# A change to a kernel

A Trainium2 kernel in Tile. Each change is traced through the code before it is run; then its result is given, and at the end why.

## The inputs

From the reference program:

~~~python
D_MODEL = 1024
BATCH = 1
SEQ = 512
DEPTH = 2
CTX_LEN = 256
GRID_W = 64
HEAD_DIM = 64
D_MIX = D_MODEL
N_GROUPS = 4
GROUP_W = D_MIX // N_GROUPS
EPS = 1e-6
ROPE_BASE = 10000.0
SWA_HEADS = GROUP_W // HEAD_DIM
SWA_KV_HEADS = SWA_HEADS // 2
SWA_WINDOW = 128
SWA_BLOCK = 128
SWA_Q = SWA_HEADS * HEAD_DIM
SWA_KV = SWA_KV_HEADS * HEAD_DIM
SWA_COLS = SWA_Q + 2 * SWA_KV
RET_HEADS = GROUP_W // HEAD_DIM
RET_W = RET_HEADS * HEAD_DIM
RET_CHUNK = 128
RET_EPS = 1e-5
RET_COLS = 4 * RET_W
RWKV_HEADS = GROUP_W // HEAD_DIM
RWKV_W = RWKV_HEADS * HEAD_DIM
RWKV_DECAY_LORA = 64
RWKV_A_LORA = 64
RWKV_GATE_LORA = 128
RWKV_EPS = 64e-5
RWKV_COLS = 3 * RWKV_W + RWKV_DECAY_LORA + RWKV_A_LORA + RWKV_GATE_LORA
MLA_HEADS = GROUP_W // HEAD_DIM
MLA_Q_LORA = 256
MLA_KV_LORA = 128
MLA_NOPE = 64
MLA_ROPE = 32
MLA_V = HEAD_DIM
MLA_QK = MLA_NOPE + MLA_ROPE
MLA_BLOCK = 128
MLA_COLS = MLA_Q_LORA + MLA_KV_LORA + MLA_ROPE
N_IN = SWA_COLS + RET_COLS + RWKV_COLS + MLA_COLS
~~~

The reference program's inputs, by name, type and shape:

~~~text
x: float32 [1, 512, 1024]
c: float32 [1, 1024]
ctx: float32 [1, 256, 1024]
c_ctx: float32 [1024]
ada_w: float32 [2, 1024, 6144]
ada_b: float32 [2, 6144]
pre_mix_g: float32 [2, 1024]
post_mix_g: float32 [2, 1024]
pre_mlp_g: float32 [2, 1024]
post_mlp_g: float32 [2, 1024]
w_in: float32 [2, 1024, 2976]
w_out: float32 [2, 1024, 1024]
swa_sink: float32 [2, 4]
ret_gn_g: float32 [2, 256]
rwkv_mu: float32 [2, 1024]
rwkv_w0: float32 [2, 2, 256]
rwkv_w_up: float32 [2, 2, 64, 256]
rwkv_a0: float32 [2, 2, 256]
rwkv_a_up: float32 [2, 2, 64, 256]
rwkv_g_up: float32 [2, 128, 256]
rwkv_kk: float32 [2, 256]
rwkv_ka: float32 [2, 256]
rwkv_rk: float32 [2, 4, 64]
rwkv_gn_g: float32 [2, 256]
mla_q_norm_g: float32 [2, 256]
mla_w_uq: float32 [2, 256, 384]
mla_kv_norm_g: float32 [2, 128]
mla_w_ukv: float32 [2, 128, 512]
mlp_w1: float32 [2, 1024, 4096]
mlp_w2: float32 [2, 4096, 1024]
~~~

## The kernel

This version passes the check below. Parts that the changes do not touch are left out, as marked.

~~~python
from contextlib import ExitStack
from itertools import chain
import numpy as np
import concourse.bass as bass
import concourse.tile as tile
from concourse import mybir
F32 = mybir.dt.float32
F32R = mybir.dt.float32r
BF16 = mybir.dt.bfloat16
AF = mybir.ActivationFunctionType
ALU = mybir.AluOpType
AX = mybir.AxisListType
PSUM = bass.MemoryType.PSUM
DRAM = bass.MemoryType.DRAM
DM = 1024
TC, TL, T = 256, 512, 768
EPS = 1e-6
C_DEC = float(np.exp(-0.5))
MLA_SCALE = 96.0 ** -0.5
CTX = (0, 256)
LAT = (256, 512)
SWA_Q, SWA_K, SWA_V = 0, 2, 3
RET_Q, RET_K, RET_V, RET_G = 4, 6, 8, 10
RW_R, RW_K, RW_V, RW_WD, RW_GD = 12, 14, 16, 18, 19
ML_Q, ML_KV = 20, 22
PRM = [("pre_mix_g", 8), ("pre_mlp_g", 8), ("ret_gn_g", 2), ("rwkv_mu", 8), ("rwkv_a0", 4), ("rwkv_kk", 2),
       ("rwkv_ka", 2), ("rwkv_rk", 2), ("rwkv_gn_g", 2), ("mla_q_norm_g", 2), ("mla_kv_norm_g", 1)]
def const_arrays():
    f = np.float32
    p = np.arange(128)
    same = (p[:, None] // 64) == (p[None, :] // 64)
# ... lines 32 to 42 left out
    L = 1
# ... lines 44 to 46 left out
        up, dn = blk & lo_s & ~lo_t, blk & ~lo_s & lo_t
# ... lines 48 to 65 left out
    def rope(n_tok, d_rot):
        d_ax = d_rot // 2
        inv = (f(10000.0) ** (-np.arange(0, d_ax, 2, dtype=f) / f(d_ax))).astype(f)
        tok = np.arange(n_tok)
        pos = np.stack([tok // 64, tok % 64], 0).astype(f)
        d = np.arange(d_rot)
        ax, half, fr = d // d_ax, (d // (d_ax // 2)) % 2, d % (d_ax // 2)
        ang = (pos[ax] * inv[fr][:, None]).astype(f)
        return np.cos(ang).astype(f), (np.sin(ang) * np.where(half == 0, -1, 1)[:, None]).astype(f)
# ... lines 75 to 89 left out
    return off, {"c_cst": cst, "c_ropea": np.ascontiguousarray(ropea), "c_roped": np.ascontiguousarray(roped),
                 "c_ret": np.ascontiguousarray(ret.reshape(2, 128, 512).astype(f)), "c_mask": np.ascontiguousarray(mk.astype(ml_dtypes.bfloat16))}
def merge(*streams):
    live = [[g, 0.0, float(tot)] for g, tot in streams]
    while live:
        z = min(live, key=lambda z: z[1] / z[2])
        try:
            z[1] += next(z[0])
        except StopIteration:
            live.remove(z)
def side_by_side(*gens):
    live = list(gens)
    while live:
        for g in list(live):
            try:
                yield next(g)
            except StopIteration:
                live.remove(g)
def run_all(g):
    for _ in g:
        pass
class Block:
    ND, NB = 17, 16
    def __init__(self, tc, I, O, coff, dbg=None):
        self.tc, self.nc, self.I, self.O, self.coff = tc, tc.nc, I, O, coff
        self.flip = 0
        self.uid = 0
    def mm(self, ps, lhsT, rhs, start, stop):
        self.nc.tensor.matmul(ps, lhsT, rhs, start=start, stop=stop)
    def tp(self, ps, x, ident):
        self.nc.tensor.matmul(ps, x, ident, start=True, stop=True, is_transpose=True)
    def rebank(self, one, two):
        self.pairs, self.free_banks = one, {1: list(range(one)), 2: list(two)}
    def pr(self, n=512):
        b = self.free_banks[1].pop(0)
        return self.ps[:, 512 * b:512 * b + n]
    def pb(self):
        b = self.free_banks[2].pop(0)
        return self.ps[:, 512 * b:512 * b + 1024]
    def ptok(self):
        return self.pb()[:, 256:1024]
    def done(self, ps):
        b = ps.offset % 4096 // 512
        if b < self.pairs:
            self.free_banks[1].append(b)
        else:
            self.free_banks[2].append(b - b % 2)
    def D(self, name, dt=F32):
        return self.mp.tile([128, 2, T], dt, tag="D", name=name, bufs=self.ND)
    def B(self, name, dt=F32):
        return self.mp.tile([128, 1024], dt, tag="B", name=name, bufs=self.NB)
    def W(self, name, n=1024):
        return self.mp.tile([128, n], F32, tag="wr", name=name, bufs=2)
    def row(self, name):
        return self.D(name).rearrange("p h x -> p (h x)")[:, 0:1024]
    def cc(self, name, rows=slice(0, 128)):
        o, n = self.coff[name]
        return self.cst[rows, o:o + n]
    def split(self, hi, lo, src, lo_eng=None):
        self.nc.scalar.copy(hi, src)
        (lo_eng or self.nc.vector).tensor_tensor(lo, src, hi.bitcast(F32), ALU.subtract)
    def lo_engine(self):
        self.flip += 1
        return self.nc.gpsimd if self.flip % 3 == 0 else self.nc.vector
    def rsqrt_small(self, ss, n, eps):
        nc = self.nc
        k = ss.shape[1]
        r = self.mp.tile([128, k], F32, tag="rs", name="rs", bufs=4)
        nc.gpsimd.tensor_scalar(r, ss, 1.0 / n, eps, ALU.mult, ALU.add)
        nc.gpsimd.tensor_tensor(r, r, self.mhalf[:, 0:1].broadcast_to([128, k]), ALU.pow)
        return r
    def head_rstd(self, blocks, tiles, mul, add, add_op, dst):
        nc, mp = self.nc, self.mp
        nb = len(blocks)
        ps = self.pr(12 * nb)
# ... lines 165 to 168 left out
        r = mp.tile([128, 24], F32, tag="hr", name="hr", bufs=2)[:, :12 * nb]
# ... lines 170 to 179 left out
        rr = mp.tile([24, 128], F32, tag="hrr", name="hrr", bufs=1)[0:12 * nb]
# ... lines 181 to 183 left out
        dd = self.dr.tile([nb, 2, T], F32, name=f"rstd{self.uid}")
        nc.sync.dma_start(dd.rearrange("q r (t x) -> (q r t) x", x=128), rr)
        for p in range(nb):
            for j in range(2):
                nc.sync.dma_start(dst[p][64 * j:64 * j + 64, 128 * t0:T], dd[p, j, 128 * t0:].partition_broadcast(64))
    def run(self):
        tc = self.tc
        with ExitStack() as es:
            en = es.enter_context
            self.cp = en(tc.tile_pool(name="const", bufs=1))
            self.mp = en(tc.tile_pool(name="main", bufs=1))
            self.ps = en(tc.tile_pool(name="psum", bufs=1, space=PSUM)).tile([128, 4096], F32, name="ps")
            self.rebank(4, (4, 6))
            self.dr = en(tc.tile_pool(name="dram", bufs=1, space=DRAM))
# ... lines 198 to 203 left out
    def start(self):
        nc, I = self.nc, self.I
        self.cst = self.cp.tile([128, I["c_cst"].shape[1]], F32, name="cst")
        nc.sync.dma_start(self.cst[:, 0:128], I["c_cst"][:, 0:128])
        rows = self.cp.tile([16, 128], F32, tag="rows", name="crows", bufs=2)
        nc.sync.dma_start(rows[0:8], I["c"].rearrange("o (k p) -> (o k) p", p=128))
        nc.sync.dma_start(rows[8:16], I["c_ctx"].rearrange("(k p) -> k p", p=128))
        self.mhalf = self.cp.tile([128, 1], F32, name="mhalf")
        nc.vector.memset(self.mhalf, -0.5)
        ps = self.pr(16)
        self.tp(ps, rows, self.cc("ident", slice(0, 16))[:, :16])
        th = self.cp.tile([128, 16], F32, name="cth")
        cs = self.cp.tile([128, 16], F32, name="ccs")
        nc.vector.tensor_copy(cs, ps)
        self.done(ps)
        nc.scalar.activation(th, cs, AF.Tanh, scale=0.5)
        nc.vector.tensor_scalar(th, th, 0.5, 0.5, ALU.mult, ALU.add)
        self.sil = self.cp.tile([128, 8, 32], F32, name="sil")
        nc.vector.memset(self.sil, 0.0)
        nc.vector.tensor_tensor(self.sil[:, :, 0:2].rearrange("p k s -> p s k"),
                                cs.rearrange("p (s k) -> p s k", s=2), th.rearrange("p (s k) -> p s k", s=2), ALU.mult)
        self.mod = [self.dr.tile([2, 6 * DM], F32, name=f"mod{l}") for l in range(2)]
        self.xs = [self.dr.tile([T, DM], F32, name=f"xs{i}") for i in range(3)]
        self.late = None
        xh = {}
        def rows(tl):
            for t in tl:
                xh[t] = self.row("x")
                nc.sync.dma_start(xh[t], self.x_src(0, t))
                self.x_norm(xh[t], xh[t], self.row("sq"))
        steps = self.ada(0, 0, "B", True)
        for k in range(4):
            next(steps)
        rows([2, 3, 4, 5])
        self.prm = [self.params(0)]
        ps = self.last_step(steps)
        nc.sync.dma_start(self.cst[:, 128:], I["c_cst"][:, 128:])
        rows([0, 1])
        mod = self.modulation(0, "pre_mix_g", ps.rearrange("p (q g e) -> p e g q", q=4, e=32)[:, 0:2])
        self.done(ps)
        self.hT = [self.D("hT", F32R) for _ in range(8)]
        self.make_hT(self.hT, xh, mod, [2, 3, 4, 5], self.row("v"))
        self.late = lambda: self.make_hT(self.hT, xh, mod, [0, 1], self.row("v"))
        self.prm.append(self.params(1))
        self.msk = self.cp.tile([128, 3, 128], BF16, name="msk")
        nc.sync.dma_start(self.msk, I["c_mask"])
    def last_step(self, g):
        while True:
            try:
                next(g)
            except StopIteration as e:
                return e.value
    def params(self, l):
        nc, I = self.nc, self.I
        n = sum(c for _, c in PRM)
        rows = self.cp.tile([n, 128], F32, tag="rows", name="prow", bufs=2)
        nc.sync.dma_start(rows, I["prm"][l])
        ps = self.pr(n)
        self.tp(ps, rows, self.cc("ident", slice(0, n))[:, :n])
        t = self.cp.tile([128, n], F32, name=f"prm{l}")
        nc.vector.tensor_copy(t, ps)
# ... lines 265 to 269 left out
        ex = self.cp.tile([128, 26], F32, name=f"prx{l}")
# ... lines 271 to 278 left out
        sk = self.cp.tile([128, 8], F32, name=f"sink{l}")
        nc.sync.dma_start(sk[:, 0:4], I["swa_sink"][l].partition_broadcast(128))
        nc.vector.tensor_scalar(sk[:, 4:8], sk[:, 0:4], -1.0, None, ALU.mult)
        d["sink"], d["nsink"] = sk[:, 0:4], sk[:, 4:8]
        return d
    def ada(self, l, part, tag, stay=False):
        nc, I = self.nc, self.I
        c0 = part * 2048
        ps = self.pr()
        bias = None
        def load_bias():
            bias = self.W("abias")[:, 0:512]
            for g in range(4):
                nc.sync.dma_start(bias[32 * g:32 * g + 32], I["ada_b"][l, c0 + 512 * g:c0 + 512 * g + 512].partition_broadcast(32))
            return bias
        if stay:
            bias = load_bias()
        for k in range(8):
            for h in range(2):
                w = self.B("adaw") if tag == "B" else self.W("adaw")
                nc.sync.dma_start(w, I["ada_w"][l, 128 * k:128 * k + 128, c0 + 1024 * h:c0 + 1024 * h + 1024])
                for j in range(2):
                    g = 2 * h + j
                    self.mm(ps[32 * g:32 * g + 32, :], self.sil[:, k, :], w[:, 512 * j:512 * j + 512], k == 0, k == 7)
            yield 1000
        if bias is None:
            bias = load_bias()
        nc.vector.tensor_tensor(bias, ps, bias, ALU.add)
        self.done(ps)
        if not stay:
            for g in range(4):
                nc.sync.dma_start(self.mod[l][:, c0 + 512 * g:c0 + 512 * g + 512], bias[32 * g:32 * g + 2, :])
            return
        ps = self.pr()
        for q in range(4):
            self.tp(ps[:, 128 * q:128 * q + 128], bias[:, 128 * q:128 * q + 128], self.cc("ident"))
        return ps
    def modulation(self, l, gname, src):
        nc = self.nc
        m = self.cp.tile([128, 32], F32, tag="modc", name="modc", bufs=1)
        nc.vector.tensor_copy(m.rearrange("p (s g q) -> p s g q", s=2, g=4), src)
        A = self.cp.tile([128, 2, 8], F32, tag="modA", name="modA", bufs=1)
        m4 = m.rearrange("p (s w k) -> p s w k", s=2, w=2)
        for s in range(2):
            nc.vector.scalar_tensor_tensor(A[:, s], m4[:, s, 1], 1.0, self.prm[l][gname], ALU.add, ALU.mult)
        return A, m4
    def mod_channels(self, l, which):
        nc = self.nc
        off, gname = ((0, "pre_mix_g") if which == 0 else (3072, "pre_mlp_g"))
        rows = self.cp.tile([32, 128], F32, tag="rows", name="mrows", bufs=2)
        for s in range(2):
            nc.sync.dma_start(rows[16 * s:16 * s + 16], self.mod[l][s, off:off + 2048].rearrange("(j p) -> j p", p=128))
        ps = self.pr(32)
        self.tp(ps, rows, self.cc("ident", slice(0, 32))[:, :32])
        mod = self.modulation(l, gname, ps.rearrange("p (s g q) -> p s g q", s=2, g=4))
        self.done(ps)
        return mod
    def x_norm(self, x, xhat, sq):
        nc = self.nc
        ss = self.mp.tile([128, 1], F32, tag="ss", name="ss", bufs=4)
        nc.scalar.activation(sq, x, AF.Square, accum_out=ss)
        r = self.rsqrt_small(ss, DM, EPS)
        nc.vector.tensor_scalar(xhat, x, r[:, 0:1], None, ALU.mult)
    def make_hT(self, hT, xh, mod, tl, room):
        nc = self.nc
        A, m4 = mod
        s, n, t0 = (1 if tl[0] < 2 else 0), 128 * len(tl), 128 * tl[0]
        cs = slice(t0, t0 + n)
        for k in range(8):
            ps = self.pr(n)
            for t in tl:
                self.tp(ps[:, 128 * t - t0:128 * t - t0 + 128], xh[t][:, 128 * k:128 * k + 128], self.cc("ident"))
            o = n * k % 1024
            v = room[:, o:o + n]
            nc.scalar.activation(v, ps, AF.Identity, bias=m4[:, s, 0, k:k + 1], scale=A[:, s, k:k + 1])
            self.done(ps)
            hi, lo = hT[k][:, 0, cs], hT[k][:, 1, cs]
            nc.vector.tensor_copy(hi, v)
            self.lo_engine().tensor_tensor(lo, v, hi.bitcast(F32), ALU.subtract)
    def load_w(self, src, shape, pool=None):
        nc = self.nc
        raw = self.mp.tile(shape, F32, tag="wr", name="wraw", bufs=2)
        nc.sync.dma_start(raw, src)
        if pool == "B":
            hi, lo = self.B("whi", F32R), self.B("wlo", F32R)
        else:
            hi = self.mp.tile(shape, F32R, tag="wh", name="whi", bufs=2)
            lo = self.mp.tile(shape, F32R, tag="wl", name="wlo", bufs=2)
        self.split(hi, lo, raw, self.lo_engine())
        return hi, lo
    def w_in(self, l, b):
        return self.load_w(self.I["w_in_b"][l, b], [128, 8, 128])
    def proj(self, ps, wh, wl, hT, segs):
        for t0, n in segs:
            s = slice(t0, t0 + n)
            for k in range(8):
                self.mm(ps[:, s], wh[:, k, :], hT[k][:, 0, s], k == 0, False)
                self.mm(ps[:, s], wh[:, k, :], hT[k][:, 1, s], False, False)
                self.mm(ps[:, s], wl[:, k, :], hT[k][:, 0, s], False, k == 7)
                if k % 2:
                    yield 2.5 * n
    def mixers(self, l, emit):
        self.rebank(4, (4, 6))
        self.sp = {}
        for nm, n in (("swa", 4), ("mla", 3), ("ret", 8)):
            self.sp[nm] = self.dr.tile([n, 128, T], F32, name=f"sp_{nm}{l}")
        self.sp["kpe"] = self.dr.tile([32, T], F32, name=f"sp_kpe{l}")
# ... lines 386 to 388 left out
        streams = [(self.rw.recur(), 200.0), (self.in_spilled(l, self.hT, emit), 115e3 if emit else 97e3)]
# ... lines 390 to 392 left out
    def in_spilled(self, l, hT, emit):
# ... lines 394 to 396 left out
        def stage():
            if st[1] == 0:
                st[0] = self.D("st")
            st[1] = 1 - st[1]
            return st[0][:, 1 - st[1]]
        def block(b, dst, full, scale):
            wh, wl = self.w_in(l, b)
            ps = self.ptok()
            segs = [LAT, CTX] if full or emit else [LAT]
            a = 0 if len(segs) == 2 else 256
            yield from self.proj(ps, wh, wl, hT, segs)
            o = stage()
            nc.scalar.activation(o[:, a:], ps[:, a:], AF.Copy, scale=scale)
            self.done(ps)
            nc.sync.dma_start(dst[:, a:], o[:, a:])
        yield from block(ML_Q, s["mla"][0], False, 1.0)
        yield from block(ML_Q + 1, s["mla"][1], False, 1.0)
        yield from block(ML_KV, s["mla"][2], True, 1.0)
        raw = self.mp.tile([128, 8, 32], F32, tag="wr", name="wraw", bufs=2)
        nc.sync.dma_start(raw, self.I["w_kpe"][l])
        w = self.mp.tile([128, 8, 64], F32R, tag="wh", name="whi", bufs=2)
        self.split(w[:, :, 0:32], w[:, :, 32:64], raw)
        ps = self.ptok()[0:64]
        for t0, n in (LAT, CTX):
            for k in range(8):
                for i in range(2):
                    self.mm(ps[:, t0:t0 + n], w[:, k, :], hT[k][:, i, t0:t0 + n], k == 0 and i == 0, k == 7 and i == 1)
                if k % 2:
                    yield 2.0 * n
# ... lines 426 to 430 left out
        for g in range(2):
            yield from block(SWA_Q + g, s["swa"][g], False, 0.125)
        yield from block(SWA_K, s["swa"][2], True, 1.0)
        yield from block(SWA_V, s["swa"][3], True, 1.0)
        for b in range(2):
            yield from block(RET_Q + b, s["ret"][b], False, 1.0)
            yield from block(RET_K + b, s["ret"][2 + b], True, 0.125)
            yield from block(RET_G + b, s["ret"][4 + b], False, 1.0)
            yield from block(RET_V + b, s["ret"][6 + b], True, 1.0)
    def attention(self, l, emit):
        merge((self.rw.tail(), 8.0), (self.mla_prep(l, emit), 16e3), (self.swa_prep(l, emit), 4e3))
        self.rebank(2, (2, 4, 6))
        rest = chain(self.rw.finish(), self.ret(l, emit), self.w_out(l, 0))
        streams = [(self.mla(l, emit), 58e3 if emit else 48e3), (self.swa(l, emit), 45e3 if emit else 38e3),
                   (rest, 40e3 if emit else 34e3)]
        if l == 0:
            streams.append((chain(*[self.ada(1, p, "W") for p in range(3)]), 24e3))
        merge(*streams)
    def ypair(self, key):
        self.y[key] = self.D("y", F32R)
        return self.y[key][:, 0], self.y[key][:, 1]
    def softmax(self, ps, n, nsink, sink, scale):
        nc, mp = self.nc, self.mp
        nm = mp.tile([128, 4], F32, tag="nm", name="nm", bufs=6)
        nc.vector.tensor_reduce(nm[:, 0:1], ps[:, :n], axis=AX.X, op=ALU.max, negate=True)
        if nsink is not None:
            nc.vector.tensor_tensor(nm[:, 0:1], nm[:, 0:1], nsink, ALU.min)
        else:
            nc.vector.tensor_tensor(nm[:, 0:1], nm[:, 0:1], scale, ALU.mult)
        p = self.B("prob")
        nc.scalar.activation(p[:, :n], ps[:, :n], AF.Exp, bias=nm[:, 0:1], scale=1.0 if scale is None else scale,
                             accum_out=nm[:, 1:2])
        self.done(ps)
        if nsink is not None:
            nc.scalar.activation(nm[:, 2:3], nm[:, 0:1], AF.Exp, bias=sink)
            nc.vector.tensor_tensor(nm[:, 1:2], nm[:, 1:2], nm[:, 2:3], ALU.add)
        nc.vector.reciprocal(nm[:, 3:4], nm[:, 1:2])
        nc.vector.tensor_scalar(p[:, :n], p[:, :n], nm[:, 3:4], None, ALU.mult)
        return p
    def transposed(self, p, n):
        pt = self.B("pt")
        nb = n // 128
        cuts = [0, nb] if nb <= 4 else [0, nb // 2, nb]
        for a, b in zip(cuts, cuts[1:]):
            ps = self.pr()
            for j in range(a, b):
                self.tp(ps[:, 128 * (j - a):128 * (j - a) + 128], p[:, 128 * j:128 * j + 128], self.cc("ident"))
# ... lines 478 to 483 left out
    def token_major(self, dst, x, how="ident"):
        ps = self.ptok()
        for t in range(6):
            if how == "ident":
                self.tp(ps[:, 128 * t:128 * t + 128], x[:, 128 * t:128 * t + 128], self.cc("ident"))
            else:
                self.mm(ps[:, 128 * t:128 * t + 128], x[:, 128 * t:128 * t + 128], self.cc(how), True, True)
        self.nc.scalar.copy(dst, ps)
        self.done(ps)
        return dst.rearrange("p (t c) -> p t c", t=6)
    def put_y(self, yh, yl, t0, n, ps):
        self.nc.scalar.copy(yh[:, t0:t0 + n], ps)
        self.nc.vector.tensor_tensor(yl[:, t0:t0 + n], ps, yh[:, t0:t0 + n].bitcast(F32), ALU.subtract)
# ... lines 497 to 511 left out
    def mla_prep(self, l, emit):
        nc, I = self.nc, self.I
# ... lines 514 to 519 left out
        C, S = rt[:, 0, 0:512], rt[:, 1, 0:512]
# ... lines 521 to 528 left out
        rq = self.cp.tile([128, 12], F32, tag="rq", name="rq", bufs=1)
# ... lines 530 to 550 left out
        rr = self.cp.tile([6, 128], F32, tag="rrow", name="rrow", bufs=1)
        nc.vector.tensor_copy(rr, pt[0:6])
        self.done(pt)
        dd = self.dr.tile([T], F32, name=f"rkv{l}")
        nc.sync.dma_start(dd.rearrange("(t x) -> t x", x=128), rr)
        nc.sync.dma_start(rk, dd.partition_broadcast(128))
        def rotate(x, r):
            ps = self.pr(512)
            self.mm(ps[r], self.cc("permd", r)[:, r], x[r, 256:], True, True)
            nc.vector.tensor_tensor(tmp[r], ps[r], S[r], ALU.mult)
            self.done(ps)
            nc.gpsimd.tensor_tensor(x[r, 256:], x[r, 256:], C[r], ALU.mult)
            nc.vector.tensor_tensor(x[r, 256:], x[r, 256:], tmp[r], ALU.add)
        def up_q(b):
            ps = self.ptok()
            for t0, n in segs:
                for k in range(2):
                    self.mm(ps[:, t0:t0 + n], wuq[:, k, 128 * b:128 * b + 128], qd[:, k, t0:t0 + n], k == 0, k == 1)
            return ps
# ... lines 570 to 573 left out
        ps = up_q(2)
# ... lines 575 to 606 left out
    def mla(self, l, emit):
        q, k, v, rq = self.mq, self.mk, self.mv, self.mrq
        def scores(key, j):
            hp, t = key
            h, nk = 2 * hp + j, 256 if t < 2 else 768
            ps = self.ptok()
            for c0, n in ([CTX] if t < 2 else [CTX, LAT]):
                self.mm(ps[:, c0:c0 + n], q[h][0:96, 128 * t:128 * t + 128], k[h][0:96, c0:c0 + n], True, True)
            return self.softmax(ps, nk, None, None, rq[:, t:t + 1]), nk
        def values(key, pts, nk):
            hp, t = key
            if ("mla", hp) not in self.y:
                self.ypair(("mla", hp))
            y = self.y["mla", hp]
            po = self.pr(128)
            for kb in range(nk // 128):
                for j in range(2):
                    self.mm(po[64 * j:64 * j + 64, :], v[:, kb, 64 * (2 * hp + j):64 * (2 * hp + j) + 64],
                            pts[j][:, kb, :], kb == 0, kb == nk // 128 - 1)
            self.put_y(y[:, 0], y[:, 1], 128 * t, 128, po)
            self.done(po)
        units = [((hp, t), j) for hp in range(2) for t in (range(6) if emit else range(2, 6)) for j in range(2)]
        return self.attend(units, scores, values)
    def swa_prep(self, l, emit):
        nc, I, s = self.nc, self.I, self.sp
# ... lines 632 to 651 left out
    def swa(self, l, emit):
        d = self.prm[l]
        qq, k, v = self.swt
        blocks = lambda t: [0, 1] + ([b for b in (t - 1, t, t + 1) if 2 <= b < 6] if t >= 2 else [])
        def scores(key, j):
            g, t = key
            kb = blocks(t)
            n = 128 * len(kb)
            r = slice(64 * j, 64 * j + 64)
            ps = self.ptok()
            qs = qq[r, g, 128 * t:128 * t + 128]
            self.mm(ps[:, 0:256], qs, k[r, 0:256], True, True)
            if t >= 2:
                self.mm(ps[:, 256:n], qs, k[r, 128 * kb[2]:128 * kb[-1] + 128], True, False)
                ms = [(i, 1 if b == t - 1 else 2) for i, b in enumerate(kb) if b >= 2 and b != t]
                for m, (i, w) in enumerate(ms):
                    self.mm(ps[:, 128 * i:128 * i + 128], self.msk[:, 0, :], self.msk[:, w, :], False, m == len(ms) - 1)
            h = 2 * j + g
            return self.softmax(ps, n, d["nsink"][:, h:h + 1], d["sink"][:, h:h + 1], None), n
        def values(key, pts, n):
            g, t = key
            kb = blocks(t)
            if ("swa", g) not in self.y:
                self.ypair(("swa", g))
            y = self.y["swa", g]
            po = self.pr(128)
            for i, b in enumerate(kb):
                for j in range(2):
                    self.mm(po[64 * j:64 * j + 64, :], v[:, b, 64 * j:64 * j + 64], pts[j][:, i, :], i == 0, i == len(kb) - 1)
            self.put_y(y[:, 0], y[:, 1], 128 * t, 128, po)
            self.done(po)
        units = [((g, t), j) for g in range(2) for t in (range(6) if emit else range(2, 6)) for j in range(2)]
        return self.attend(units, scores, values)
    def ret(self, l, emit):
        nc, I = self.nc, self.I
# ... lines 687 to 693 left out
        for hp in range(2):
# ... lines 695 to 727 left out
            S, U = cjx(self.B("rS")[:, 0:T]), cjx(pu)
# ... lines 729 to 737 left out
            P = []
# ... lines 739 to 771 left out
    def gate_row(self, l, s, off, gname):
        nc = self.nc
        g, t = self.row("gate"), self.row("gain")
        nc.sync.dma_start(g, self.mod[l][s, off:off + 1024].partition_broadcast(128))
        nc.sync.dma_start(t, self.I[gname][l].partition_broadcast(128))
        nc.gpsimd.tensor_tensor(g, g, t, ALU.mult)
        return g
    def closing(self, l, which, src, dst, mod, hT, room):
        nc = self.nc
        gates = {c: self.gate_row(l, c, *which) for c in range(2 if l == 0 else 1)}
        prev, pairs, xh = [], [], {}
        row1 = lambda: self.mp.tile([128, 1], F32, tag="ss", name="ss", bufs=4)
        def finish_rows():
            t, y, x, sq, ss, free = prev.pop()
            r = self.rsqrt_small(ss, DM, EPS)
            nc.vector.scalar_tensor_tensor(sq, y, r[:, 0:1], gates[int(t < 2)], ALU.mult, ALU.mult)
            if free:
                self.done(y)
            nc.vector.tensor_tensor(x, x, sq, ALU.add)
            nc.sync.dma_start(dst(t), x)
            if hT is None:
                return lambda: None
            s2 = row1()
            nc.scalar.activation(sq, x, AF.Square, accum_out=s2)
            def scale():
                r2 = self.rsqrt_small(s2, DM, EPS)
                nc.vector.tensor_scalar(sq, x, r2[:, 0:1], None, ALU.mult)
                xh[t] = sq
                if t % 2:
                    pairs.append([t - 1, t])
            return scale
        def step(t, y=None, add=None, free=False):
            if pairs:
                self.make_hT(hT, xh, mod, pairs.pop(), room())
            scale = finish_rows() if prev else (lambda: None)
            if t is None:
                scale()
                if pairs:
                    self.late = lambda: self.make_hT(hT, xh, mod, pairs.pop(), room())
                return
            x, sq, ss = self.row("x"), self.row("sq"), row1()
            nc.sync.dma_start(x, src(t))
            if add is not None:
                nc.vector.tensor_tensor(y, y, add, ALU.add)
                self.done(add)
            nc.scalar.activation(sq, y, AF.Square, accum_out=ss)
            scale()
            prev.append((t, y, x, sq, ss, free))
        return step
    def x_src(self, l, t):
        if l == 0:
            return self.I["ctx"][0, 128 * t:128 * t + 128] if t < 2 else self.I["x"][0, 128 * (t - 2):128 * (t - 1)]
        return self.xs[1][128 * t:128 * t + 128]
    ORDER = [("mla", 0), ("mla", 1), ("swa", 0), ("swa", 1), ("ret", 0), ("ret", 1), ("rwkv", 0), ("rwkv", 1)]
    def w_out(self, l, half):
        if half == 0:
            self.wo = {}
        for j in range(8):
            raw = self.W("wraw")[:, 0:512]
            self.nc.sync.dma_start(raw, self.I["w_out_k"][l, j][:, 512 * half:512 * half + 512])
            w = self.B("wo", F32R).rearrange("p (h c) -> p h c", h=2)
            self.split(w[:, 0], w[:, 1], raw, self.lo_engine())
            self.wo[half, j] = w
            yield 500
    def out(self, l, emit):
        nc = self.nc
        tiles = [2, 3, 4, 5] + ([0, 1] if emit else [])
        run_all(self.w_out(l, 1))
        mod = self.mod_channels(l, 1)
        self.hT = [self.y[key] for key in self.ORDER]
        yp = {}
        def half(t, nh):
            if t not in yp:
                yp[t] = self.pb()
            ps = yp[t][:, 512 * nh:512 * nh + 512]
            ts_ = slice(128 * t, 128 * t + 128)
            for j, key in enumerate(self.ORDER):
                y, w = self.y[key], self.wo[nh, j]
                self.mm(ps, y[:, 0, ts_], w[:, 0], j == 0, False)
                self.mm(ps, y[:, 0, ts_], w[:, 1], False, False)
                self.mm(ps, y[:, 1, ts_], w[:, 0], False, j == 7)
        tile_of = lambda d: lambda t: d[128 * t:128 * t + 128]
        step = self.closing(l, (2048, "post_mix_g"), lambda t: self.x_src(l, t), tile_of(self.xs[2 * l]), mod, self.hT,
                            lambda: self.row("v"))
        half(tiles[0], 0)
        half(tiles[1], 0)
        for t in tiles:
            if t != tiles[0] and t != tiles[1]:
                half(t, 0)
            half(t, 1)
            step(t, yp[t], free=True)
        step(None)
    def mlp(self, l, emit):
        nc, I = self.nc, self.I
        tiles = [2, 3, 4, 5] + ([0, 1] if emit else [])
        hT = self.hT
        ya = {}
        a0 = 0 if emit else 256
        NS = 8
        def up(sc, down_sc):
            f, wd = [], []
            segs = [LAT] if sc else [(256, 256), (512, 256)]
            segs = segs + [CTX] if emit else segs
            ahead = {}
            if self.late:
                for b in range(2):
                    ahead[b] = *self.load_w(I["w1_b"][l, b], [128, 8, 128]), self.ptok()
                    run_all(self.proj(ahead[b][2], *ahead[b][:2], hT, segs[:len(segs) - 1]))
                self.late()
                self.late = None
            for b in range(4):
                if sc < NS and b not in ahead:
                    wh, wl = self.load_w(I["w1_b"][l, 4 * sc + b], [128, 8, 128])
                if down_sc >= 0:
                    r0 = 512 * down_sc + 128 * b
                    wd.append(self.load_w(I["mlp_w2"][l, r0:r0 + 128, :], [128, 1024], "B"))
                if sc == NS:
                    continue
                ff = self.D("f", F32R)
                if b in ahead:
                    wh, wl, ps = ahead[b]
                    run_all(self.proj(ps, wh, wl, hT, segs[-1:]))
                else:
                    ps = self.ptok()
                    run_all(self.proj(ps, wh, wl, hT, segs))
                fh, fl = ff[:, 0, a0:], ff[:, 1, a0:]
                if b % 2 == 0:
                    rr = self.D("fr")
                fr = rr[:, b % 2, a0:]
                nc.scalar.activation(fr, ps[:, a0:], AF.Relu)
                self.done(ps)
                nc.scalar.activation(fh, fr, AF.Square)
                nc.gpsimd.tensor_tensor(fr, fr, fr, ALU.mult)
                nc.vector.tensor_tensor(fl, fr, fh.bitcast(F32), ALU.subtract)
                f.append(ff)
            return f, wd
        def down(sc, f, wd, after=None):
            for t in tiles:
                ts_ = slice(128 * t, 128 * t + 128)
                ps = self.pb()
                for nh in range(2):
                    cs = slice(512 * nh, 512 * nh + 512)
                    for b in range(4):
                        wh, wl = wd[b]
                        self.mm(ps[:, cs], f[b][:, 0, ts_], wh[:, cs], b == 0, False)
                        self.mm(ps[:, cs], f[b][:, 0, ts_], wl[:, cs], False, False)
                        self.mm(ps[:, cs], f[b][:, 1, ts_], wh[:, cs], False, b == 3)
                if after:
                    after(t, ya[t], add=ps)
                    continue
                if sc == 0:
                    ya[t] = self.B("ya")
                    nc.vector.tensor_copy(ya[t], ps)
                else:
                    nc.vector.tensor_tensor(ya[t], ya[t], ps, ALU.add)
                self.done(ps)
            if after:
                after(None)
        def body():
            f, _ = up(0, -1)
            for sc in range(NS):
                yield 1
                fn, wd = up(sc + 1, sc)
                yield 1
                if sc == NS - 1:
                    mod = None
                    if l == 0:
                        mod = self.mod_channels(1, 0)
                        self.hT = [self.D("hT", F32R) for _ in range(8)]
                    tile_of = lambda d: lambda t: d[128 * t:128 * t + 128]
                    dst = tile_of(self.xs[1]) if l == 0 else lambda t: self.O["out"][0, 128 * (t - 2):128 * (t - 1)]
                    after = self.closing(l, (5120, "post_mlp_g"), tile_of(self.xs[2 * l]), dst, mod, self.hT if l == 0 else None,
                                         lambda: self.B("v"))
                    down(sc, f, wd, after)
                else:
                    down(sc, f, wd)
                f = fn
        run_all(body())
class Rwkv:
    def __init__(self, K, l, emit):
        self.K, self.l, self.emit = K, l, emit
        self.nc, self.mp, self.d = K.nc, K.mp, K.prm[l]
    def project(self, hT):
        K, nc, mp, d = self.K, self.nc, self.mp, self.d
        I, l = K.I, self.l
        self.dv = K.dr.tile([2, 128, T], F32, name=f"sp_rwv{l}")
        self.ds = K.dr.tile([2, 128, T], F32, name=f"sp_rws{l}")
        self.do = K.dr.tile([2, 128, 2, T], F32, name=f"sp_rwo{l}")
        self.dsg = K.dr.tile([128, T], F32, name=f"sp_rwg{l}")
        self.k, self.kh, self.r, wa = K.D("rwk"), K.D("rwkh"), K.D("rwr"), K.D("rwa")
        self.wa = wa[:, 0]
        v = K.D("rwv")
        a0 = 0 if self.emit else 256
        blocks = [(2, RW_K, True, "k"), (3, RW_K + 1, True, "k"), (6, RW_WD, True, "wa"), (0, RW_R, False, "r"),
                  (1, RW_R + 1, False, "r"), (4, RW_V, True, "v"), (5, RW_V + 1, True, "v"), (7, RW_GD, False, "sg")]
        ahead = {}
        for b, c0, full, nm in blocks[:2]:
            ahead[b] = *K.w_in(l, c0), K.ptok()
            run_all(K.proj(ahead[b][2], *ahead[b][:2], hT, [LAT]))
        K.late()
        K.late = None
        norm = None
        for b, c0, full, nm in blocks:
            segs = [LAT, CTX] if full or self.emit else [LAT]
            a = 0 if len(segs) == 2 else 256
            if b in ahead:
                wh, wl, ps = ahead[b]
                run_all(K.proj(ps, wh, wl, hT, [CTX]))
            else:
                wh, wl = K.w_in(l, c0)
                ps = K.ptok()
                run_all(K.proj(ps, wh, wl, hT, segs))
            if norm:
                next(norm, 0)
            zs = K.D("zs")
            z, s = zs[:, 0], zs[:, 1]
# ... lines 988 to 1021 left out
    def tables(self):
        K, nc, mp = self.K, self.nc, self.mp
        I, l = K.I, self.l
# ... lines 1025 to 1029 left out
        self.E = mp.tile([128, 2, 2, 2, 66], F32, tag="E", name="E", bufs=1)
# ... lines 1031 to 1043 left out
    def normalise(self):
        K, nc, d = self.K, self.nc, self.d
        sq = K.D("ksq")
        for p in range(2):
            nc.vector.tensor_scalar(self.kh[:, p], self.k[:, p], d["rwkv_kk"][:, p:p + 1], None, ALU.mult)
            nc.scalar.activation(sq[:, p], self.kh[:, p], AF.Square)
        pair = [sq[:, 0], sq[:, 1]]
        yield from K.head_rstd(pair, list(range(6)), 1.0, 1e-12, ALU.max, pair)
        for p in range(2):
            nc.vector.tensor_tensor(self.kh[:, p], self.kh[:, p], sq[:, p], ALU.mult)
    def iclr(self, tiles, ta):
        K, nc = self.K, self.nc
        ps = K.pr(512).rearrange("p (d q x) -> p d q x", d=2, q=2)
        ta = ta.rearrange("p (d q x) -> p d q x", d=2, q=2)
        for dr in range(2):
            for p in range(2):
                t0 = 128 * tiles[dr]
                K.mm(ps[:, dr, p], self.wup[64:128, 256 * dr + 128 * p:256 * dr + 128 * p + 128], self.wa[64:128, t0:t0 + 128], True, True)
                nc.scalar.activation(ta[:, dr, p], ps[:, dr, p], AF.Tanh, bias=self.d["a05"][:, 2 * dr + p:2 * dr + p + 1], scale=0.5)
        K.done(ps)
        return ta
# ... lines 1065 to 1083 left out
    def front(self, u, tiles, un):
# ... lines 1085 to 1087 left out
        ps = K.pr(512)
# ... lines 1089 to 1093 left out
        nc.scalar.activation(lw, lw, AF.Tanh, scale=0.5)
        nc.gpsimd.tensor_scalar(lw, lw, -0.5 * C_DEC, -0.5 * C_DEC, ALU.mult, ALU.add)
        ps = K.pr(512)
# ... lines 1097 to 1100 left out
        E = self.E.rearrange("p d q c x -> p (d q c) x")
# ... lines 1102 to 1105 left out
        wc = mp.tile([128, 2, 2, 2, 1], F32, tag="wc", name="wc", bufs=3)
# ... lines 1107 to 1111 left out
        KR = K.B("KR").rearrange("p (d q c w x) -> p d q c w x", d=2, q=2, c=2, w=2)
# ... lines 1113 to 1120 left out
        BK = K.B("BK").rearrange("p (d q c w x) -> p d q c w x", d=2, q=2, c=2, w=2)
# ... lines 1122 to 1135 left out
    def gram(self, un):
        K, nc = self.K, self.nc
        KR, BK = un["KR"], un["BK"]
        G = K.D("G").rearrange("p d (w z x) -> p d w z x", w=3, z=4)
# ... lines 1140 to 1166 left out
    def inverse(self, u, un):
# ... lines 1168 to 1181 left out
        L = 2
# ... lines 1183 to 1216 left out
    def steps(self, u, tiles, un):
# ... lines 1218 to 1224 left out
        for step in range(2):
# ... lines 1226 to 1255 left out
            if emit:
# ... lines 1257 to 1263 left out
                ot = mp.tile([128, 2, 2, 64], F32, tag="ot", name="ot", bufs=1)
# ... lines 1265 to 1267 left out
            if not last:
                wb = lambda r, dr: wc[r, dr, :, cs[dr], :].broadcast_to([r.stop - r.start, 2, 64])
                tmp = mp.tile([128, 2, 2, 64], F32, tag="sn", name="sn", bufs=1)
# ... lines 1271 to 1281 left out
                S = Sn
# ... lines 1283 to 1287 left out
        self.tiles = tiles = [(orders[0][u], orders[1][u]) for u in range(6)]
# ... lines 1289 to 1305 left out
    def tail(self):
        yield from self.steps(5, self.tiles[5], self.un[5])
    def finish(self):
        K, nc, d = self.K, self.nc, self.d
        tq0 = 0 if self.emit else 256
        segs = [LAT, CTX] if self.emit else [LAT]
        sx = K.D("fin")
        sg, gup = sx[:, 0], sx[:, 1, 0:256]
        nc.sync.dma_start(sg[:, tq0:], self.dsg[:, tq0:])
        nc.sync.dma_start(gup, K.I["rwkv_g_up"][self.l])
        for p in range(2):
            (of, ob), (bo, bs) = ([x[:, 0], x[:, 1]] for x in [K.D("fin") for _ in range(2)])
            nc.sync.dma_start(of[:, tq0:], self.do[0][:, p, tq0:])
            nc.sync.dma_start(ob[:, tq0:], self.do[1][:, p, tq0:])
            nc.sync.dma_start(bo[:, tq0:], self.dv[p][:, tq0:])
            nc.sync.dma_start(bs[:, tq0:], self.ds[p][:, tq0:])
            nc.gpsimd.tensor_tensor(bo[:, tq0:], bo[:, tq0:], bs[:, tq0:], ALU.mult)
            nc.vector.tensor_tensor(of[:, tq0:], of[:, tq0:], ob[:, tq0:], ALU.add)
            sq = K.B("fsq")
            nc.scalar.activation(sq[:, tq0:T], of[:, tq0:], AF.Square)
            yield 500
            yield from K.head_rstd([sq], list(range(tq0 // 128, 6)), 1.0 / 64, 64e-5, ALU.add, [ob])
            yield 1000
            y = of[:, tq0:]
            nc.vector.scalar_tensor_tensor(y, y, d["rwkv_gn_g"][:, p:p + 1], ob[:, tq0:], ALU.mult, ALU.mult)
            nc.vector.tensor_tensor(y, y, bo[:, tq0:], ALU.add)
            yh, yl = K.ypair(("rwkv", p))
            for t0, n in segs:
                ps = K.pr(n)
                K.mm(ps, gup[:, 128 * p:128 * p + 128], sg[:, t0:t0 + n], True, True)
                nc.vector.tensor_tensor(of[:, t0:t0 + n], of[:, t0:t0 + n], ps, ALU.mult)
                K.done(ps)
                K.put_y(yh, yl, t0, n, of[:, t0:t0 + n])
            yield 1300
_INS = ["x", "c", "ctx", "c_ctx", "ada_w", "ada_b", "post_mix_g", "post_mlp_g", "swa_sink", "rwkv_w0", "rwkv_w_up",
# ... lines 1341 to 1361 left out
def kernel(**inputs):
# ... lines 1363 to 1367 left out
    I = {}
    for name, a in arrays.items():
        I[name] = nc.dram_tensor(f"in_{name}_dram", a.shape, mybir.dt.from_np(a.dtype), kind="ExternalInput").ap()
    O = {"out": nc.dram_tensor("out_0_dram", (1, TL, DM), F32, kind="ExternalOutput").ap()}
# ... lines 1372 to 1376 left out
~~~

## The check

Each version is built for the chip and then run in the instruction-level simulator with its race detector on. The run must end, and the outputs must be finite and agree with the reference within bounds. A version can fail by a data race, a semaphore race, a deadlock, NaN or inf, wrong values, a read of memory that it has not written, or a refusal by the build. The simulator fills memory that was never written with NaN and refuses most reads of bytes that still belong to an earlier tile. Tile gives a tile its slot at its first write; tiles of one tag take their slots in the order in which the code first writes them, while other ready work may be reordered; a deadlock over slots is found when the kernel is built.

## Change 1, to the kernel above

~~~diff
--- before.py
+++ after.py
@@ -222,6 +222,8 @@
         nc.vector.memset(self.sil, 0.0)
         nc.vector.tensor_tensor(self.sil[:, :, 0:2].rearrange("p k s -> p s k"),
                                 cs.rearrange("p (s k) -> p s k", s=2), th.rearrange("p (s k) -> p s k", s=2), ALU.mult)
+        self.ones32 = self.cp.tile([128, 32], F32, name="ones32")
+        nc.vector.memset(self.ones32, 1.0)
         self.mod = [self.dr.tile([2, 6 * DM], F32, name=f"mod{l}") for l in range(2)]
         self.xs = [self.dr.tile([T, DM], F32, name=f"xs{i}") for i in range(3)]
         self.late = None
@@ -313,6 +315,38 @@
         for q in range(4):
             self.tp(ps[:, 128 * q:128 * q + 128], bias[:, 128 * q:128 * q + 128], self.cc("ident"))
         return ps
+    def ada_vector(self, l):
+        nc, I = self.nc, self.I
+        acc, ring = self.D("aacc"), self.D("aw")
+        at = lambda i: (I["ada_w"][l, 128 * (i % 8):128 * (i % 8) + 128, 768 * (i // 8):768 * (i // 8) + 768], ring[:, i % 2])
+        load = lambda i: nc.sync.dma_start(at(i)[1], at(i)[0])
+        load(0)
+        for g in range(8):
+            for k in range(8):
+                i = 8 * g + k
+                if k < 7:
+                    load(i + 1)
+                for s in range(2):
+                    sil, w = self.sil[:, k, s:s + 1], at(i)[1]
+                    if k == 0:
+                        nc.scalar.activation(acc[:, s], w, AF.Copy, scale=sil)
+                    else:
+                        nc.vector.scalar_tensor_tensor(acc[:, s], w, sil, acc[:, s], ALU.mult, ALU.add)
+                yield 1
+            bias = ring[:, 0, 0:384]
+            ps = self.pr(384)
+            cuts = [(s, h, slice(64 * s + 32 * h, 64 * s + 32 * h + 32), slice(384 * h, 384 * h + 384)) for s in range(2) for h in range(2)]
+            for s, h, r, c in cuts:
+                self.mm(ps[r], self.ones32, acc[:, s, c], True, True)
+                nc.sync.dma_start(bias[r], I["ada_b"][l, 768 * g + c.start:768 * g + c.stop].partition_broadcast(32))
+            yield 1
+            nc.vector.tensor_tensor(bias, ps, bias, ALU.add)
+            self.done(ps)
+            for s, h, r, c in cuts:
+                nc.sync.dma_start(self.mod[l][s:s + 1, 768 * g + c.start:768 * g + c.stop], bias[r.start:r.start + 1])
+            if g < 7:
+                load(8 * g + 8)
+            yield 1
     def modulation(self, l, gname, src):
         nc = self.nc
         m = self.cp.tile([128, 32], F32, tag="modc", name="modc", bufs=1)
@@ -443,8 +477,6 @@
         rest = chain(self.rw.finish(), self.ret(l, emit), self.w_out(l, 0))
         streams = [(self.mla(l, emit), 58e3 if emit else 48e3), (self.swa(l, emit), 45e3 if emit else 38e3),
                    (rest, 40e3 if emit else 34e3)]
-        if l == 0:
-            streams.append((chain(*[self.ada(1, p, "W") for p in range(3)]), 24e3))
         merge(*streams)
     def ypair(self, key):
         self.y[key] = self.D("y", F32R)
@@ -868,25 +900,27 @@
         ya = {}
         a0 = 0 if emit else 256
         NS = 8
-        def up(sc, down_sc):
-            f, wd = [], []
+        wds = []
+        def load_down():
+            if ahead_of[0]:
+                ahead_of[0] -= 1
+            elif len(wds) < 4 * NS:
+                r0 = 128 * len(wds)
+                wds.append(self.load_w(I["mlp_w2"][l, r0:r0 + 128, :], [128, 1024], "B"))
+        ahead_of = [2]
+        def up(sc, bs, f):
             segs = [LAT] if sc else [(256, 256), (512, 256)]
             segs = segs + [CTX] if emit else segs
             ahead = {}
             if self.late:
-                for b in range(2):
+                for b in bs:
                     ahead[b] = *self.load_w(I["w1_b"][l, b], [128, 8, 128]), self.ptok()
                     run_all(self.proj(ahead[b][2], *ahead[b][:2], hT, segs[:len(segs) - 1]))
                 self.late()
                 self.late = None
-            for b in range(4):
-                if sc < NS and b not in ahead:
+            for b in bs:
+                if b not in ahead:
                     wh, wl = self.load_w(I["w1_b"][l, 4 * sc + b], [128, 8, 128])
-                if down_sc >= 0:
-                    r0 = 512 * down_sc + 128 * b
-                    wd.append(self.load_w(I["mlp_w2"][l, r0:r0 + 128, :], [128, 1024], "B"))
-                if sc == NS:
-                    continue
                 ff = self.D("f", F32R)
                 if b in ahead:
                     wh, wl, ps = ahead[b]
@@ -896,26 +930,30 @@
                     run_all(self.proj(ps, wh, wl, hT, segs))
                 fh, fl = ff[:, 0, a0:], ff[:, 1, a0:]
                 if b % 2 == 0:
-                    rr = self.D("fr")
-                fr = rr[:, b % 2, a0:]
+                    self.rr = self.D("fr")
+                fr = self.rr[:, b % 2, a0:]
                 nc.scalar.activation(fr, ps[:, a0:], AF.Relu)
                 self.done(ps)
                 nc.scalar.activation(fh, fr, AF.Square)
                 nc.gpsimd.tensor_tensor(fr, fr, fr, ALU.mult)
                 nc.vector.tensor_tensor(fl, fr, fh.bitcast(F32), ALU.subtract)
                 f.append(ff)
-            return f, wd
+                for _ in range(2 if sc == NS - 1 and b >= 2 else 1):
+                    load_down()
+                yield 1
         def down(sc, f, wd, after=None):
             for t in tiles:
                 ts_ = slice(128 * t, 128 * t + 128)
                 ps = self.pb()
-                for nh in range(2):
+                order = [(nh, b) for nh in range(2) for b in range(4)]
+                if after and t == tiles[0]:
+                    order.sort(key=lambda z: z[1] == 3)
+                for nh, b in order:
                     cs = slice(512 * nh, 512 * nh + 512)
-                    for b in range(4):
-                        wh, wl = wd[b]
-                        self.mm(ps[:, cs], f[b][:, 0, ts_], wh[:, cs], b == 0, False)
-                        self.mm(ps[:, cs], f[b][:, 0, ts_], wl[:, cs], False, False)
-                        self.mm(ps[:, cs], f[b][:, 1, ts_], wh[:, cs], False, b == 3)
+                    wh, wl = wd[b]
+                    self.mm(ps[:, cs], f[b][:, 0, ts_], wh[:, cs], b == 0, False)
+                    self.mm(ps[:, cs], f[b][:, 0, ts_], wl[:, cs], False, False)
+                    self.mm(ps[:, cs], f[b][:, 1, ts_], wh[:, cs], False, b == 3)
                 if after:
                     after(t, ya[t], add=ps)
                     continue
@@ -925,14 +963,17 @@
                 else:
                     nc.vector.tensor_tensor(ya[t], ya[t], ps, ALU.add)
                 self.done(ps)
+                yield 1
             if after:
                 after(None)
         def body():
-            f, _ = up(0, -1)
+            f = []
+            yield from up(0, [0, 1], f)
+            yield from up(0, [2, 3], f)
             for sc in range(NS):
-                yield 1
-                fn, wd = up(sc + 1, sc)
-                yield 1
+                fn = []
+                if sc < NS - 1:
+                    yield from up(sc + 1, [0, 1], fn)
                 if sc == NS - 1:
                     mod = None
                     if l == 0:
@@ -942,11 +983,19 @@
                     dst = tile_of(self.xs[1]) if l == 0 else lambda t: self.O["out"][0, 128 * (t - 2):128 * (t - 1)]
                     after = self.closing(l, (5120, "post_mlp_g"), tile_of(self.xs[2 * l]), dst, mod, self.hT if l == 0 else None,
                                          lambda: self.B("v"))
-                    down(sc, f, wd, after)
+                    yield from down(sc, f, wds[4 * sc:4 * sc + 4], after)
                 else:
-                    down(sc, f, wd)
+                    yield from down(sc, f, wds[4 * sc:4 * sc + 4])
+                    yield from up(sc + 1, [2, 3], fn)
                 f = fn
-        run_all(body())
+        ada, due = self.ada_vector(1) if l == 0 else iter(()), 0.0
+        for i, _ in enumerate(body()):
+            if i == NS * (4 + len(tiles)) - len(tiles) - 4:
+                run_all(ada)
+            due += 1.25 * (i >= 4)
+            while due >= 1:
+                next(ada, 0)
+                due -= 1
 class Rwkv:
     def __init__(self, K, l, emit):
         self.K, self.l, self.emit = K, l, emit
~~~

### Trace

1. Hunks in order.
 - `start`: new const tile `ones32` [128, 32], memset to 1.0.
 - `ada_vector`: two D tiles (`aacc`, `aw`), one bank from `pr(384)`, DMAs into `self.mod[l]`.
 - `attention`: the `ada(1, p, "W")` stream goes.
 - `mlp.up`: takes a block list and `f`; yields; down weights go to `wds` through `load_down`; `rr` becomes `self.rr`.
 - `mlp.down`: matmul order changes for the first tile of the last chunk; yields per tile.
 - `body`: half-chunks of `up` around `down`, with ada steps paced by `due`.

2. `ones32`. It costs 128 bytes per partition in the const pool, so no sum is formed. The memset covers all of it, in `start`, before any use. Closed.

3. Coverage of `mod[1]`. The removed stream wrote 3 × 2048 = 6144 columns for both rows. The new code has g = 0..7 at 768 columns each, also 6144. Each g writes s = 0, 1 and h = 0, 1, with `c` = 0:384 or 384:768. Row s comes from `sil[:, k, s:s+1]`, matching the old row `32 * g + s`. Columns 0 and 1 of `sil` are filled in `start`. Nothing is missing.

4. The ring, by hand.
 - g = 0: `load(0)` fills ring half 0. At k = 0, `load(1)` fills half 1 and half 0 is consumed. At k = 6, `load(7)` fills half 1 and half 0 is read. At k = 7 there is no load, and half 1 is read.
 - `bias = ring[:, 0, 0:384]`: could it overwrite a live weight? Half 0 was last read at k = 6, earlier in the code, so the bias DMA waits by a tracked WAR.
 - `load(8)` (g < 7) refills half 0 after the four DMAs out of `bias` are traced; again a tracked WAR. Index 8 is even, so it lands where k = 0 of g = 1 reads.
 - Last g = 7: k = 7 reads `load(63)`, rows 896:1024, columns 5376:6144, within bounds.

5. Arithmetic. At k = 0 ScalarE writes `acc[:, s]` as w × sil, so no stale sum enters; k = 1..7 add on VectorE. `ones32` as stationary then sums 128 partitions into 32 equal rows. Is `scale=sil` legal on a Copy? The Trainium skill's ScalarE page gives ACTIVATE a scale that may be a per-partition pointer operand, and `make_hT` passes one too, with Identity. It does not single Copy out, so a small builder doubt remains. `scalar_tensor_tensor` has a [128, 1] scalar and two SBUF inputs, all starting at partition 0, so the quadrant hazard does not arise.

6. PSUM in `ada_vector`. The four outputs are rows 0:32, 32:64, 64:96 and 96:128 of one bank, 384 fp32 = 1536 bytes. Each is `start=True`. Would one clear another's bits? The Trainium skill's PSUM page makes the zero region bank × written quadrant, and each matmul is complete by itself. All 128 rows are written before `tensor_tensor(bias, ps, bias, ALU.add)`, and all 128 bias rows are loaded. Only one PSUM input is used. The four matmuls share the full-height row tile, so the row-tile collision does not apply.

7. Could the bank held across a yield starve `pr`? If the bank state is as `attention` left it (2 singles, 3 pairs; `run` is partly left out), body steps between yields from i = 4 on use `ptok`/`pb`, which are pairs. `late()` uses `pr`, but inside `up(0, ...)`, before i = 4. A pop therefore always finds a bank.

8. Pacing. For l = 0 there are 6 tiles. `up(0)` yields i = 0..3. Each sc = 0..6 yields 2 + 6 + 2 = 10, so i = 4..73. sc = 7 yields nothing, because the `after` path continues past the yield. The threshold is 8 × 10 − 6 − 4 = 70, which is reached. `ada_vector` has 8 × 10 = 80 yields. From i = 4 to 69 there are 66 × 1.25 = 82 calls, so it is already exhausted by then. `mod_channels(1, 0)` is traced after i = 73, so it reads written DRAM in tracked order. For l = 1, `iter(())` absorbs `next(ada, 0)`.

9. `wds` indices. `ahead_of` swallows the calls at b = 0, 1 of `up(0)`. b = 2, 3 append 0, 1; `up(1, [0, 1])` appends 2, 3. `down(0)` slices `wds[0:4]` at its call, when all four exist. In the middle, `up(4, [2, 3])` appends 16, 17 and `up(5, [0, 1])` appends 18, 19, before `down(4)` takes 16:20. At the end `up(6, [2, 3])` gives 24, 25, `up(7, [0, 1])` gives 26, 27, and `up(7, [2, 3])` doubles to 28..31, before `down(7)` takes 28:32. Row 128 × 31 ends at 4096 = 8 × 512, as before.

10. Slots of tag B (16). Live at a `down`: four pairs = 8, plus `ya` = 6, total 14. The next pairs are written after that `down` in code, so the old ones can be released. In `down(7)` two remain for `v`, the same 14 + v that the old order needed.

11. Slots of tag D (17), the tightest place. hT holds 8. At the peak `f` holds 4 of chunk sc and 2 of sc + 1 (6), the live `fr` is 1, and `aacc` and `aw` are 2: 17 exactly.
 - First trip: at i = 4 hT 8, `f` 5, `fr` 1 and the ada pair 2 make 16; the sixth `f` makes 17.
 - Does a seventh `f` or another `fr` arrive before a release? `up(1, [2, 3])` comes after `down(0)`, whose matmuls are the last readers of four `f`. A new `fr` replaces one whose last reader, the `fl` subtraction, precedes it; when `up(2, [0])` writes its `fr`, `f` is 4.
 - No waited-for release depends on a later D tile: ada steps need only their own two tiles and a bank. No cycle.
 - End: ada's tiles are done by i = 70, and the old hT is last read in `up(7, [2, 3])`. What remains is `f` 4 plus the closing's rows and the new hT, as in the old tail.

12. `down` order. The sort for the first tile gives (0,0..2), (1,0..2), (0,3), (1,3). Each nh is its own bank, with start at b = 0 and stop at b = 3, so neither group clears the other. `after` still frees `ps` through `add`. `self.rr` is set at b = 0 or 2 and read at b = 1 or 3 of the same call. For the late start, `ahead` covers exactly `[0, 1]`, and `up(0, [2, 3])` finds `self.late` None and hT complete.

13. Forecast. No fault follows from the printed lines. The riskiest accesses are the D slots at 17 of 17, closed by placing `up(sc + 1, [2, 3], fn)` after `down`, and the reuse of `ring[:, 0, 0:384]`, closed by `if k < 7` and by `load(8 * g + 8)` following the DMAs out. Residual doubt lies in the builder and the left-out lines. A pass is expected.

Verdict before the run: it passes the check (chance of passing: 87 in 100).

### Result

The version passed the check.

## Why change 1 passed

A near version deadlocked:

~~~text
DeadlockException: Deadlock detected!
Tile whi_9861 (needed by I-9863, InstTensorCopy from kernel.py::149) is waiting for a slot of tag 'B' of pool 'main' (bufs=16); all of that tag's slots are held by whi_9384, whi_9449, whi_9665, whi_9730, whi_9796, wlo_9385, wlo_9450, wlo_9666, wlo_9731, wlo_9797, ya_7411, ya_7437, ya_7463, ya_7489, ya_7515, ya_7541.
Tile wraw_9931 (needed by I-9932, InstDMACopy from kernel.py::361) is waiting for a slot of tag 'wr' of pool 'main' (bufs=2); all of that tag's slots are held by wraw_9859, wraw_9925.
If the tiles on a line above must be live at the same time, raise bufs= for their tag or give some of them another tag.
[cut]
~~~

From that version to this one (the hunks that bear on the fault; 5 others are left out):

~~~diff
--- before.py
+++ after.py
@@ -869,5 +901,13 @@
         a0 = 0 if emit else 256
         NS = 8
-        def up(sc, bs, f, wd):
+        wds = []
+        def load_down():
+            if ahead_of[0]:
+                ahead_of[0] -= 1
+            elif len(wds) < 4 * NS:
+                r0 = 128 * len(wds)
+                wds.append(self.load_w(I["mlp_w2"][l, r0:r0 + 128, :], [128, 1024], "B"))
+        ahead_of = [2]
+        def up(sc, bs, f):
             segs = [LAT] if sc else [(256, 256), (512, 256)]
             segs = segs + [CTX] if emit else segs
@@ -899,6 +939,6 @@
                 nc.vector.tensor_tensor(fl, fr, fh.bitcast(F32), ALU.subtract)
                 f.append(ff)
-                r0 = 512 * sc + 128 * b
-                wd.append(self.load_w(I["mlp_w2"][l, r0:r0 + 128, :], [128, 1024], "B"))
+                for _ in range(2 if sc == NS - 1 and b >= 2 else 1):
+                    load_down()
                 yield 1
         def down(sc, f, wd, after=None):
@@ -926,11 +968,11 @@
                 after(None)
         def body():
-            f, wd = [], []
-            yield from up(0, [0, 1], f, wd)
-            yield from up(0, [2, 3], f, wd)
+            f = []
+            yield from up(0, [0, 1], f)
+            yield from up(0, [2, 3], f)
             for sc in range(NS):
-                fn, wn = [], []
+                fn = []
                 if sc < NS - 1:
-                    yield from up(sc + 1, [0, 1] if sc < NS - 2 else [0, 1, 2, 3], fn, wn)
+                    yield from up(sc + 1, [0, 1], fn)
                 if sc == NS - 1:
                     mod = None
~~~

The version passed. The near version ran out of tag B, which has 16 slots. In the near version `up` loaded each block's own down weights, and for `sc == 6` all four blocks of chunk 7 came before `down(6)`. The held list fits: 6 `ya` plus five hi/lo pairs, likely chunk 6's four and chunk 7's first, makes 16. The next `whi` waits on `down(6)`, the last reader of chunk 6's pairs. The two held `wr` slots are likely the raw w2 tiles of blocks 1 and 2, both needing B slots; the waiting `wraw_9931` is then block 3's w1. So block 3's projection stalls, and `down(6)` likely stalls behind it through PSUM pair reuse. The rest of the cycle is cut.

Here `ahead_of = [2]` lags the loads by two blocks, and `up(sc + 1, [2, 3], fn)` follows `down`. At any `down` with six tiles, four pairs and 6 `ya` make 14, so no raw tile waits on a `down` placed after it.

The rule comes from the message and the code: a tag has `bufs` slots, and a writer waits until one is released. Tag D also fits: 8 `hT`, 6 `f`, 1 `fr` and the ada pair make 17. That the chip completes is not run.

The trace in hindsight. Step 10 decided it: "Live at a `down`: four pairs = 8, plus `ya` = 6, total 14" against 16, supported by step 9's load indices. It did not follow the two `wr` raw slots, the other half of the near deadlock, though its count already keeps them from blocking. Step 11's sum of 17 stands. The pass settles for the build the doubt about `scale=sil` on Copy in step 5. Step 7 assumed the bank state after `attention`, with `run` partly left out.

To carry over. When weight loads move ahead of their consumers, count the slots of both the staging tag and the final tag at the consumer, including loads traced before it that cannot finish until it releases slots.
